# A change to a kernel

A Trainium2 kernel in raw Bass. Each change is traced through the code before it is run; then its result is given, and at the end why.

## The inputs

From the reference program:

~~~python
D_MODEL = 1024
BATCH = 1
SEQ = 1024
DEPTH = 1
CTX_LEN = 256
GRID_W = 64
DN_HEADS = 4
DN_DK = 128
DN_DV = 128
SSM_HEADS = 8
SSM_P = 64
SSM_N = 128
SSM_G = 2
CHUNK = 64
CONV_K = 3
N_EXPERTS = 16
EC_CAPACITY_FACTOR = 2
D_EXPERT = 512
EPS = 1e-6
DN_QK = DN_HEADS * DN_DK
DN_VW = DN_HEADS * DN_DV
SSM_DI = SSM_HEADS * SSM_P
SSM_BC = SSM_G * SSM_N
D_MIX = DN_VW + SSM_DI
CONV_SPLITS = (DN_QK, DN_QK, DN_VW, SSM_DI, SSM_BC, SSM_BC)
CONV_CH = sum(CONV_SPLITS)
REST_SPLITS = (DN_VW, SSM_DI, 2 * DN_HEADS, 2 * DN_HEADS, 2 * SSM_HEADS)
D_IN_PROJ = CONV_CH + sum(REST_SPLITS)
kernel_name = "hybrid_dit_deltanet_ssd_ecmoe"
_drawn_inputs = setup_inputs
def setup_inputs(seed: int = 0) -> dict:
    key = jax.random.key(seed)
    ks = jax.random.split(key, 24)
    f32 = jnp.float32
    def nrm(k, shape, scale):
        return jax.random.normal(k, shape, f32) * scale
    def a_log(k, shape):
        return jnp.log(jax.random.uniform(k, shape, f32, 1.0, 16.0))
    def dt_bias(k, shape):
        dt = jnp.exp(jax.random.uniform(k, shape, f32, float(np.log(1e-3)), float(np.log(1e-1))))
        return dt + jnp.log(-jnp.expm1(-dt))
    return {
        "x": nrm(ks[0], (BATCH, SEQ, D_MODEL), 1.0),
        "c": nrm(ks[1], (BATCH, D_MODEL), 1.0),
        "ctx": nrm(ks[2], (BATCH, CTX_LEN, D_MODEL), 1.0),
        "c_ctx": nrm(ks[3], (D_MODEL,), 1.0),
        "ada_w": nrm(ks[4], (DEPTH, D_MODEL, 6 * D_MODEL), 0.3 * D_MODEL ** -0.5),
        "ada_b": nrm(ks[5], (DEPTH, 6 * D_MODEL), 0.02),
        "norm_g": 1.0 + nrm(ks[6], (DEPTH, 4, D_MODEL), 0.1),
        "w_in": nrm(ks[7], (DEPTH, D_MODEL, D_IN_PROJ), D_MODEL ** -0.5),
        "conv_w": nrm(ks[8], (DEPTH, CONV_CH, CONV_K, CONV_K), 1.0 / CONV_K),
        "conv_b": nrm(ks[9], (DEPTH, CONV_CH), 0.02),
        "dn_A_log": a_log(ks[10], (DEPTH, 2, DN_HEADS)),
        "dn_dt_bias": dt_bias(ks[11], (DEPTH, 2, DN_HEADS)),
        "dn_norm_g": 1.0 + nrm(ks[12], (DEPTH, DN_DV), 0.1),
        "ssm_A_log": a_log(ks[13], (DEPTH, 2, SSM_HEADS)),
        "ssm_dt_bias": dt_bias(ks[14], (DEPTH, 2, SSM_HEADS)),
        "ssm_D": 1.0 + nrm(ks[15], (DEPTH, SSM_HEADS), 0.1),
        "ssm_norm_g": 1.0 + nrm(ks[16], (DEPTH, SSM_DI), 0.1),
        "w_out": nrm(ks[17], (DEPTH, D_MIX, D_MODEL), D_MIX ** -0.5),
        "router_w": nrm(ks[18], (DEPTH, D_MODEL, N_EXPERTS), D_MODEL ** -0.5),
        "exp_w_gate": nrm(ks[19], (DEPTH, N_EXPERTS, D_MODEL, D_EXPERT), D_MODEL ** -0.5),
        "exp_w_up": nrm(ks[20], (DEPTH, N_EXPERTS, D_MODEL, D_EXPERT), D_MODEL ** -0.5),
        "exp_w_down": nrm(ks[21], (DEPTH, N_EXPERTS, D_EXPERT, D_MODEL), D_EXPERT ** -0.5),
    }
def setup_inputs(seed=0):
    import zlib
    import numpy as np
    out = dict(_drawn_inputs(seed))
    spreads = {}
    factors = {'ctx': 31.077,
     'c_ctx': 33.638,
     'conv_b': 3.783,
     'dn_A_log': 3.173,
     'dn_norm_g': 3.249,
     'ssm_D': 30.134,
     'ssm_A_log': 3.371,
     'ssm_dt_bias': 2.968,
     'ssm_norm_g': 3.802}
    for name, (base, spread) in spreads.items():
        noise = np.random.default_rng([zlib.crc32(name.encode()), seed]).standard_normal(out[name].shape)
        drawn = base * np.exp(spread * noise) if base else spread * noise
        out[name] = jnp.asarray(drawn.astype(out[name].dtype))
    for name, factor in factors.items():
        out[name] = (out[name] * factor).astype(out[name].dtype)
    return out
~~~

## The kernel

This version passes the check below. Parts that the changes do not touch are left out, as marked.

~~~python
from contextlib import ExitStack
import concourse.bass as bass
from concourse import mybir
P = 128
F32 = mybir.dt.float32
U32 = mybir.dt.uint32
ALU = mybir.AluOpType
ACT = mybir.ActivationFunctionType
AX = mybir.AxisListType
EPS = 1e-6
NEG = -1.0e30
def hybrid_block(nc, x, c, ctx, c_ctx, ada_w, ada_b, norm_g, w_in, conv_w, conv_b, dn_A_log, dn_dt_bias,
                 dn_norm_g, ssm_A_log, ssm_dt_bias, ssm_D, ssm_norm_g, w_out, router_w,
                 exp_w_gate, exp_w_up, exp_w_down, out):
    T, D = x.shape[1:]
    TC = ctx.shape[1]
    DN_H, DK, SSM_H, SSM_P, SSM_G, GW = 4, 128, 8, 64, 2, 64
    KD = D // P
    NL, NC = T // P, TC // P
    NT = NL + NC
    TA = T + TC
    E_N, F = exp_w_gate.shape[1], exp_w_gate.shape[3]
# ... lines 23 to 28 left out
    HPG = SSM_H // SSM_G
# ... lines 30 to 54 left out
    with ExitStack() as es:
# ... lines 56 to 58 left out
        def sem(name):
            if name not in sems:
                sems[name] = es.enter_context(nc.semaphore(name))
            return sems[name]
        ident = sb("ident", [P, P])
        ones = sb("ones", [P, P])
        cum_mask = sb("cum_mask", [P, 2, P])
# ... lines 66 to 89 left out
        AREA = 49664
        arena = sb("arena", [P, AREA])
        at = [0]
# ... lines 93 to 102 left out
        BT = take(SSM_G * TA).rearrange("p (h t) -> p h t", h=SSM_G)
# ... lines 104 to 145 left out
        kst = [arena[:, XT0 + i * NT * P:XT0 + (i + 1) * NT * P].rearrange("p (t n) -> p t n", t=NT) for i in range(2)]
        def square(ap):
            return ap.rearrange("p (j i) -> p j i", i=BL)
        yo_f = arena[:, VT0:VT0 + 3072].rearrange("p (d f) -> p d f", d=3)
        z_f = arena[:, VT0 + 3072:VT0 + 6144].rearrange("p (d f) -> p d f", d=3)
        kb_f = arena[:, XT0 + 2560:XT0 + 3584]
        kb1_f = arena[:, XT0 + 3584:XT0 + 4608]
        kbc_f = ctmp[:, 0:1024]
        x1_f = arena[:, STG0:STG0 + 1024]
# ... lines 155 to 157 left out
        zbuf = [cacc[i][:, 0:T] for i in range(2)]
        ztok = [ctmp[:, 0:T].rearrange("p (t n) -> p t n", t=NL), arena[:, 48128:48128 + T].rearrange("p (t n) -> p t n", t=NL)]
        ps = [es.enter_context(nc.psum_tensor(f"ps{i}", [P, 512], F32)) for i in range(8)]
# ... lines 161 to 169 left out
        for i in range(DN_H):
            tiles.append((OFF_K + i * P, "k", i, True))
        for i in range(SSM_G):
            tiles.append((OFF_B + i * P, "B", i, True))
        for i in range(DN_H):
            tiles.append((OFF_Q + i * P, "q", i, False))
        for i in range(SSM_G):
            tiles.append((OFF_C + i * P, "C", i, False))
        for i in range(QK // P):
            tiles.append((OFF_Z + i * P, "zd", i, False))
        for i in range(DI // P - 1):
            tiles.append((OFF_Z + QK + i * P, "zs", i, False))
        for i in range(QK // P):
            tiles.append((OFF_V + i * P, "v", i, True))
        for i in range(DI // P):
            tiles.append((OFF_X + i * P, "x", i, True))
        tiles.append((OFF_Z + QK + DI - P, "zs", DI // P - 1, False))
# ... lines 187 to 198 left out
        XG = [(0, 4), (4, 4), (8, 2)]
# ... lines 200 to 203 left out
        jobs = [[] for _ in range(NM + 1)]
# ... lines 205 to 211 left out
        jobs[1].append(("sums", 0, 0))
# ... lines 213 to 215 left out
        for i in range(SSM_G):
# ... lines 217 to 238 left out
        lnb, lnp = (arena[:, XT0 + 2560 + i * 80:XT0 + 2560 + (i + 1) * 80].rearrange("p (t h) -> p t h", t=NT) for i in range(2))
        nG = ga
        beta_f = beta[:].rearrange("p t d h -> p t (d h)")
        def heads(ap, h=DN_H):
            return ap.rearrange("p (h n) -> p h n", h=h)
# ... lines 244 to 247 left out
        def bh(ap, h=DN_H):
            return ap.unsqueeze(1).to_broadcast([P, h, ap.shape[1]])
        def cols(t, n=1):
            return slice(t * P, (t + n) * P)
        at[0] = W0
        L4 = DN_H * P
        E, AT, G32, G64, kgT, qgT, QE, ktail, R, U, S = ([] for _ in range(11))
        E8, xw, hs, ost, XY = ([] for _ in range(5))
        for d in range(2):
            both = take(L4)
            G32.append(both[:, 0:DN_H * BL].rearrange("p (h n) -> p h n", h=DN_H))
            G64.append(both[:, DN_H * BL:3 * DN_H * BL].rearrange("p (h n) -> p h n", h=DN_H))
            if d == 0:
                aside = [take(L4).rearrange("p (h n) -> p h n", h=DN_H) for _ in range(2)]
            else:
                at[0] += 2 * L4
            for lst in (kgT, qgT):
                lst.append(take(L4).rearrange("p (h n) -> p h n", h=DN_H))
            if d == 1:
                at[0] = W0 + KD * TA + KD * P
                for lst in (E, AT):
                    for _ in range(2):
                        lst.append(take(L4).rearrange("p (h n) -> p h n", h=DN_H))
                for _ in range(3):
                    XY.append(take(2 * L4).rearrange("p (x n) -> p x n", n=P))
                QE.append(aside[0])
                ktail.append(aside[1])
            for lst in (QE, ktail, R, U, S) if d == 0 else (R, U, S):
                lst.append(take(L4).rearrange("p (h n) -> p h n", h=DN_H))
            E8.append(take(SSM_H * P).rearrange("p (h n) -> p h n", h=SSM_H))
            at[0] += DI
            for lst in (xw, hs):
                lst.append(take(DI).rearrange("p (h n) -> p h n", h=SSM_H))
            OST1 = at[0]
            ost.append(take(QK + DI))
        for _ in range(2):
            E.append(take(L4).rearrange("p (h n) -> p h n", h=DN_H))
        assert at[0] <= 49152
        def e_of(step):
            d, n = step
            return E[2 * (n % 2) + d]
        DN, SM = slice(0, DN_H), slice(DN_H, GD)
        TOP, HALF = slice(0, P - BL), P // 2
        A_R = ((TOP, slice(BL, P)), (slice(0, P), TOP))
        def quarter(b):
            return slice(b * BL, (b + 1) * BL)
        def half(b):
            return slice(b * HALF, (b + 1) * HALF)
        PAIRS = (((0, 1), (2, 3)), ((1, 0), (3, 2)))
        FROM, INTO = (half(0), half(1)), (half(1), half(0))
        def xy_of(d, n):
            return XY[0] if d == 0 else XY[1 + n % 2]
# ... lines 300 to 306 left out
        NS = NT
        LAST = NS - 1
        steps = [(s % 2, s // 2) for s in range(2 * NS)]
        def turn(d, n):
            return 2 * n - 1 + d
# ... lines 312 to 319 left out
        def lat(step):
            return step is not None and step[1] >= NC
        def nl(step):
            return step[1] - NC
        d_uses = []
        for step in steps:
            if lat(step):
# ... lines 327 to 342 left out
        def hold(bank, n):
            steady = cum_mask[:].rearrange("p d n -> p (d n)")
            for _ in range(n):
# ... lines 346 to 351 left out
        def near(n, ds):
            for h in range(DN_H):
                for k in range(2):
                    for d in ds:
                        a, b = PAIRS[d][k]
                        last = nc.tensor.matmul(heads(bA[d][:])[quarter(b), h, 0:BL], AT[d][quarter(a), h, quarter(b)],
# ... lines 358 to 361 left out
        def pe_scan(pe):
# ... lines 363 to 382 left out
            def block_pairs(n):
                pe.wait_ge(sem("s_wq"), phase(n, 1))
                for h in range(DN_H):
                    for k in range(2):
                        for d in range(2):
                            a, b = PAIRS[d][k]
                            mm(heads(bA[d][:])[quarter(a), h, 0:BL], G32[d][quarter(b), h, :], y_of(d, n)[quarter(b), h, quarter(b)],
                               start=True, stop=True)
                for h in range(DN_H):
                    for d in range(2):
                        a, b = PAIRS[d][d]
                        last = mm(heads(bA[d][:])[quarter(b), h, BL:2 * BL], y_of(d, n)[quarter(b), h, quarter(b)],
# ... lines 395 to 403 left out
            def block_halves(n):
                pe.wait_ge(sem("s_wq"), phase(n, 3))
                for h in range(DN_H):
                    for d in range(2):
                        last = mm(heads(bA[d][:])[FROM[d], h, HALF:P], G64[d][INTO[d], h, :],
                                  y_of(d, n)[INTO[d], h, INTO[d]], start=True, stop=True)
                last.then_inc(sem("s_blk"), 1)
            def solve(step):
# ... lines 412 to 416 left out
                else:
                    rhs = heads(vtok[:, tile_of(step), :])
# ... lines 419 to 421 left out
            def outputs_s(step):
                d, n = step
                pe.wait_ge(sem("s_qg"), turn(d, nl(step) + 1))
                if nl(step) > 0:
                    pe.wait_ge(sem("s_o"), turn(d, nl(step)))
                for h in range(DN_H):
                    mm(out_of(d, h), qgT[d][:, h, :], S[d][:, h, :], start=(h == 0), stop=False)
            def outputs_u(step):
                d, n = step
                pe.wait_ge(sem("s_u"), turn(d, n + 1))
                pe.wait_ge(sem("s_qe"), turn(d, nl(step) + 1))
# ... lines 433 to 440 left out
            def from_state(step):
# ... lines 442 to 445 left out
                for g in range(SSM_G):
                    last = mm(D_[:, g * 256:(g + 1) * 256], CT[:, g, cols(t)],
                              flat(hs[d][:, g * HPG:(g + 1) * HPG, :]), start=True, stop=True)
                last.then_inc(sem("s_fs"), 1)
            def from_chunk(step):
                d, n = step
                D_ = state_bank("ydiag", step)
                pe.wait_ge(sem("s_sc"), turn(d, nl(step) + 1))
                x_ = heads(xtok[:, tile_of(step), :], SSM_H)
                for h in range(SSM_H):
                    for rows in (half(0), half(1)):
                        last = mm(D_[rows, h * SSM_P:(h + 1) * SSM_P], E8[d][:, h, rows], x_[:, h, :],
                                  start=True, stop=True)
                last.then_inc(sem("s_fc"), 1)
            def to_state(step):
# ... lines 461 to 464 left out
                for g in range(SSM_G):
                    last = mm(D_[:, g * 256:(g + 1) * 256], Btok[:, t, g * P:(g + 1) * P],
                              flat(xw[d][:, g * HPG:(g + 1) * HPG, :]), start=True, stop=True)
                last.then_inc(sem("s_ts"), 1)
            for s in range(-1, 2 * NS):
# ... lines 470 to 477 left out
                if lat(own):
# ... lines 479 to 481 left out
                if lat(own):
# ... lines 483 to 487 left out
                if lat(own):
# ... lines 489 to 495 left out
                if lat(own):
# ... lines 497 to 507 left out
                last = nc.scalar.activation(e_of(step)[:, h, :], e_of(step)[:, h, :], ACT.Exp,
                                            bias=nG[:, tile_of(step), d, h:h + 1])
            last.then_inc(sem("s_ee"), 1)
        def act_scan(act):
            a = nc.scalar.activation
            def decay8(step):
                d, n = step
                act.wait_ge(sem("s_d8"), turn(d, nl(step) + 1))
                for h in range(SSM_H):
                    g = DN_H + h
                    last = a(E8[d][:, h, :], E8[d][:, h, :], ACT.Exp, bias=nG[:, tile_of(step), d, g:g + 1])
                last.then_inc(sem("s_e8"), 1)
            def tail_k(step):
                d, n = step
                t = tile_of(step)
                act.wait_ge(sem(f"ld_kt{d}"), 16 * (n + 1))
# ... lines 524 to 528 left out
            def near_out(n):
                act.wait_ge(sem("s_blk"), phase(n, 1))
                for d in range(2):
                    last = a(G32[d], heads(bA[d][:])[:, :, 0:BL], ACT.Copy)
                last.then_inc(sem("s_wq"), 1)
            def pairs_out(n):
                act.wait_ge(sem("s_blk"), phase(n, 2))
                for d in range(2):
                    a_, b = PAIRS[d][d]
                    minus(x_of(d, n)[quarter(b), :, quarter(a_)], heads(bA[d][:])[quarter(b), :, BL:2 * BL])
                    for a_, b in PAIRS[d]:
                        last = minus(y_of(d, n)[quarter(a_), :, quarter(b)], heads(bA[d][:])[quarter(a_), :, 0:BL])
                last.then_inc(sem("s_wq"), 1)
            def far_out(n):
                act.wait_ge(sem("s_blk"), phase(n, 3))
                for d in range(2):
                    last = a(G64[d][INTO[d]], heads(bA[d][:])[INTO[d], :, HALF:P], ACT.Copy)
                last.then_inc(sem("s_wq"), 1)
            def halves_out(n):
                act.wait_ge(sem("s_blk"), phase(n, 4))
                for d in range(2):
                    last = minus(y_of(d, n)[FROM[d], :, INTO[d]], heads(bA[d][:])[FROM[d], :, HALF:P])
                last.then_inc(sem("s_wq"), 1)
            for s in range(-2, 2 * NS):
                own = steps[s] if s >= 0 else None
                nxt = steps[s + 1] if -1 <= s < 2 * NS - 1 else None
# ... lines 555 to 559 left out
                if own:
                    d, _ = own
                    act.wait_ge(sem("s_xr"), turn(d, own[1] + 1))
                    a(U[d], heads(bB[d][:]), ACT.Copy).then_inc(sem("s_u"), 1)
# ... lines 564 to 571 left out
                if lat(own):
                    d, _ = own
                    if nl(own) > 0:
                        act.wait_ge(sem(f"st_o{d}"), 16 * nl(own))
                    act.wait_ge(sem("s_op"), turn(d, nl(own) + 1))
                    a(ost[d][:, 0:QK], bC[d][:], ACT.Copy).then_inc(sem("s_o"), 1)
                if n is not None:
                    far_out(n)
                if lat(nxt):
                    decay8(nxt)
                if n is not None:
                    halves_out(n)
                if nxt and nxt[1] < LAST:
                    tail_k(nxt)
        def masked(out, d, n):
            return nc.vector.tensor_tensor(out, out, bh(neg_mask[:, d, :], n), ALU.add)
        def mask_dn(dve, step):
            d, n = step
            dve.wait_ge(sem(f"ld_e{d}"), 16 * (n + 1))
            masked(e_of(step), d, DN_H).then_inc(sem("s_de"), 1)
        def dve_scan(dve, link):
            v = nc.vector
            def mask_ssm(step):
                d, n = step
                dve.wait_ge(sem(f"ld_e8{d}"), 16 * (nl(step) + 1))
                masked(E8[d], d, SSM_H).then_inc(sem("s_d8"), 1)
            def block_a(step):
                d, n = step
                dve.wait_ge(sem(f"ld_at{d}"), 16 * (n + 1))
                dve.wait_ge(sem("s_ee"), turn(d, n + 1))
                at_ = region(AT[d], A_R[d])
                v.tensor_tensor(at_, at_, region(e_of(step), A_R[d]), ALU.mult).then_inc(sem("s_at"), 1)
            def rest(step):
# ... lines 605 to 607 left out
            def new_s(step):
# ... lines 609 to 613 left out
                else:
                    for h in range(DN_H):
                        last = v.scalar_tensor_tensor(S[d][:, h, :], S[d][:, h, :], eGt[:, t, d, h:h + 1],
                                                      bB[d][:, h * P:(h + 1) * P], ALU.mult, ALU.add)
                last.then_inc(sem("s_s"), 1)
            def new_hs(step):
# ... lines 620 to 622 left out
                if n == 0:
                    last = v.tensor_copy(flat(hs[d]), D_[:])
                else:
                    dve.wait_ge(sem("s_hg"), turn(d, n))
                    last = v.tensor_tensor(flat(hs[d]), flat(hs[d]), D_[:], ALU.add)
                last.then_inc(sem("s_hs"), 1)
            def y_off(step):
                d, n = step
                dve.wait_ge(sem("s_fs"), turn(d, nl(step) + 1))
                if nl(step) > 0:
                    dve.wait_ge(sem(f"st_o{d}"), 16 * nl(step))
                v.tensor_tensor(heads(ost[d][:, QK:QK + DI], SSM_H), heads(d_bank("yoff", step)[:], SSM_H),
                                bc(eG[:, tile_of(step), d, SM], SSM_P), ALU.mult).then_inc(sem("s_yoff"), 1)
            def y_diag(step):
                d, n = step
                dve.wait_ge(sem("s_fc"), turn(d, nl(step) + 1))
                dve.wait_ge(sem("s_yoff"), turn(d, nl(step) + 1))
                v.tensor_tensor(ost[d][:, QK:QK + DI], ost[d][:, QK:QK + DI], d_bank("ydiag", step)[:], ALU.add)\
                    .then_inc(sem("s_yd"), 1)
            def scores(step):
                d, n = step
                t = tile_of(step)
                dve.wait_ge(sem("s_e8"), turn(d, nl(step) + 1))
                for g in range(SSM_G):
                    hh = slice(g * HPG, (g + 1) * HPG)
                    last = v.tensor_tensor(E8[d][:, hh, :], E8[d][:, hh, :], bh(BT[:, g, cols(t)], HPG), ALU.mult)
                last.then_inc(sem("s_sc"), 1)
            for s in range(-2, 2 * NS):
                own = steps[s] if s >= 0 else None
                nxt = steps[s + 1] if -1 <= s < 2 * NS - 1 else None
                two = steps[s + 2] if s + 2 < 2 * NS else None
                three = steps[s + 3] if s + 3 < 2 * NS else None
                four = steps[s + 4] if s + 4 < 2 * NS else None
                if own and own[1] > 0:
                    rest(own)
                if s >= 1 and steps[s - 1][1] < NC:
                    new_s(steps[s - 1])
                    new_hs(steps[s - 1])
                if lat(own):
                    scores(own)
                    y_off(own)
                if lat(nxt):
                    mask_ssm(nxt)
                if s % 2 == 0 and two:
                    block_a(two)
                    block_a(three)
                if s % 2 == 1 and four:
                    mask_dn(dve, three)
                    mask_dn(dve, four)
                if lat(own):
# ... lines 673 to 677 left out
        def pool_scan(pool):
            p = nc.gpsimd
            def with_eg(step):
# ... lines 681 to 683 left out
                if lat(step):
                    if nl(step) > 0:
                        pool.wait_ge(sem("s_op"), turn(d, nl(step)))
                    p.tensor_tensor(qgT[d], qT[:, :, cols(t)], kgT[d], ALU.mult).then_inc(sem("s_qg"), 1)
                    pool.wait_ge(sem("s_qg"), turn(d, nl(step) + 1))
                p.tensor_tensor(kgT[d], kT[:, :, cols(t)], kgT[d], ALU.mult).then_inc(sem("s_kg"), 1)
            def decayed_hs(step):
                d, n = step
                t = tile_of(step)
                if lat(step):
                    pool.wait_ge(sem("s_fs"), turn(d, nl(step) + 1))
                pool.wait_ge(sem("s_hs"), turn(d, n))
                p.tensor_tensor(hs[d], hs[d], bc(eGt[:, t, d, SM], SSM_P), ALU.mult).then_inc(sem("s_hg"), 1)
            def query_e(step):
                d, n = step
                pool.wait_ge(sem(f"ld_qk{d}"), 16 * (nl(step) + 1))
                pool.wait_ge(sem("s_ee"), turn(d, n + 1))
                p.tensor_tensor(QE[d], QE[d], e_of(step), ALU.mult).then_inc(sem("s_qe"), 1)
            def tail_x(step):
# ... lines 703 to 706 left out
                p.tensor_tensor(xw[d], heads(xtok[:, t, :], SSM_H), bc(wtail[:, t, d, SM], SSM_P), ALU.mult)\
# ... lines 708 to 714 left out
            p.memset(flat(XY[0]), 0.0).then_inc(sem("zero"), 1)
            pool.wait_ge(sem("conv"), n_conv(NM))
            for i in (1, 2):
                p.memset(flat(XY[i]), 0.0).then_inc(sem("zero"), 1)
# ... lines 719 to 722 left out
            for s in range(-2, 2 * NS):
                own = steps[s] if s >= 0 else None
                nxt = steps[s + 1] if -1 <= s < 2 * NS - 1 else None
                two = steps[s + 2] if s + 2 < 2 * NS else None
                if nxt and nxt[1] > 0:
                    with_eg(nxt)
                if nxt and nxt[1] < LAST:
                    tail_x(nxt)
                if own and 0 < own[1] < LAST:
                    decayed_hs(own)
                if lat(nxt):
                    query_e(nxt)
        def sp_scan(sp_, last_in):
            def load_e(step):
                d, n = step
                r = (tile_of(step) * 2 + d) * GD
                if n > 0:
                    sp_.wait_ge(sem("s_de"), turn(d, n))
                if n > 1:
# ... lines 742 to 773 left out
            def load_e8(step):
                d, n = step
                if nl(step) > 0:
                    sp_.wait_ge(sem("s_fc"), turn(d, nl(step)))
                r = (tile_of(step) * 2 + d) * GD + DN_H
                sp_.dma_start(flat(E8[d]), g_dram[r:r + SSM_H].rearrange("g p -> (g p)").unsqueeze(0)
                              .to_broadcast([P, SSM_H * P])).then_inc(sem(f"ld_e8{d}"), 16)
            def load_qk(step):
                d, n = step
                if nl(step) > 0:
                    sp_.wait_ge(sem("s_op"), turn(d, nl(step)))
# ... lines 785 to 809 left out
            for s in range(-1, 2 * NS):
# ... lines 811 to 823 left out
                if lat(two):
# ... lines 825 to 830 left out
                if lat(own) and s < 2 * NS - 2:
                    scan_store(sp_, own)
        def scan_store(sp_, step):
            d, n = step
            sp_.wait_ge(sem("s_o"), turn(d, nl(step) + 1))
            sp_.wait_ge(sem("s_yd"), turn(d, nl(step) + 1))
            sp_.dma_start(scan_dram[d, tile_of(step)], ost[d]).then_inc(sem(f"st_o{d}"), 16)
        at[0] = 0
        fb = [take(D) for _ in range(2)]
        bb = [take(D) for _ in range(2)]
        zb_ = [take(DI) for _ in range(2)]
        zt_ = [take(QK).rearrange("p (h n) -> p h n", h=DN_H) for _ in range(2)]
        xr = [take(D) for _ in range(2)]
        mixT = [take(D).rearrange("p (k n) -> p k n", k=KD) for _ in range(2)]
        h2 = [take(D) for _ in range(2)]
        h2T = [take(D).rearrange("p (k n) -> p k n", k=KD) for _ in range(2)]
        rowv = take(3 * D).rearrange("p (r n) -> p r n", r=3)
        assert at[0] <= XT0
        at[0] = W0
        x2 = take(NL * D).rearrange("p (t n) -> p t n", t=NL)
        E2, TH = 2 * E_N, T // 2
        tk = take(4 * P).rearrange("p (r n) -> p r n", r=4)
        WO0 = at[0]
# ... lines 854 to 856 left out
        sq, rs, sm = ([take(8) for _ in range(2)] for _ in range(3))
        rwide = take(KD * BL).rearrange("p (k n) -> p k n", k=KD)
        lparts = [take(P) for _ in range(2)]
        fold2 = take(BL)
        lbias = take(E_N)
        rcol = arena[:, 49152:49152 + 4 * KD].rearrange("p (r k) -> p r k", r=4)
        assert at[0] <= OST1
# ... lines 864 to 866 left out
        topi = take(P).bitcast(U32)[0:E2, 0:CAP]
        two = take(4 * E2).rearrange("p (r n) -> p r n", r=4)
        pick = take(2 * E_N).rearrange("p (r n) -> p r n", r=2)
        same = take(P)
        idxT = take(E_N).bitcast(U32)
        gateT = take(E_N)
        lmax = take(NL)
        at[0] = 0
        ew = []
        for _ in range(2):
            wg = take(KD * F).rearrange("p (k n) -> p k n", k=KD)
            wu = take(KD * F).rearrange("p (k n) -> p k n", k=KD)
            wd = take(KF * D).rearrange("p (k n) -> p k n", k=KF)
            ew.append((wg, wu, wd))
        NX = 4
        xs = [take(D) for _ in range(2)]
        assert at[0] <= W0
        at[0] = WO0
        xs += [take(D) for _ in range(NX - 2)]
        xsT = [take(D).rearrange("p (k n) -> p k n", k=KD) for _ in range(2)]
        hid = [take(F) for _ in range(2)]
        hidT = [take(F).rearrange("p (k n) -> p k n", k=KF) for _ in range(2)]
        ye = [take(D) for _ in range(2)]
        assert at[0] <= WO0 + KD * D
        gu_bank = (2, 6)
        def down_bank(e):
            return gu_bank[EL % 2] if e == E_N - 1 else 4
        LE = 2
        EL = E_N - LE
        yt = arena[:, 0:NL * D].rearrange("p (t n) -> p t n", t=NL)
        assert NL * D == 2 * KD * F and EL % 2 == 0
        x2r, yr = (xs[EL % NX - 2], xs[EL % NX - 1]), (xs[EL % NX], xs[EL % NX + 1])
        assert NX == 4 and EL % NX == 2
# ... lines 900 to 908 left out
        out_rows = out.rearrange("a t d -> (a t) d")
# ... lines 910 to 917 left out
        def sp_tail(sp_):
# ... lines 919 to 925 left out
            def load(t):
# ... lines 927 to 931 left out
                for dst, src in ((fb[s], scan_dram[0, o]), (bb[s], scan_dram[1, o]), (zb_[s], z_dram[o]),
                                 (zt_[s], zt_dram[:, :, cols(o)].rearrange("h e t -> e h t"))):
# ... lines 934 to 971 left out
            sp_.wait_ge(sem("y_sc"), 16 * EL)
            sp_.wait_ge(sem("gu"), 2 * EL + 2)
# ... lines 974 to 982 left out
            sp_.wait_ge(sem("out_rows"), 16 * LE)
        def pe_tail(pe):
# ... lines 985 to 1065 left out
            pe.wait_ge(sem("route"), 2)
# ... lines 1067 to 1071 left out
            pe.wait_ge(sem("route"), 3)
# ... lines 1073 to 1075 left out
            pe.wait_ge(sem("route"), 5)
            tr(ps[1][:, 0:P], pick[:, 1, E_N - 1:E_N].to_broadcast([P, P]), ident[:]).then_inc(sem("affps"), 1)
# ... lines 1078 to 1103 left out
            def down(e):
# ... lines 1105 to 1107 left out
                if e == E_N - 1:
                    pe.wait_ge(sem("hid"), EL + 1)
# ... lines 1110 to 1133 left out
            pe.wait_ge(sem("ye"), EL + 1)
# ... lines 1135 to 1137 left out
        def act_tail(act):
# ... lines 1139 to 1220 left out
            act.wait_ge(sem("route"), 1)
# ... lines 1222 to 1224 left out
            def xs_copy(e, h):
# ... lines 1226 to 1228 left out
                a(xsT[e % 2][:, 4 * h:4 * h + 4, :], heads(ps[0][:]), ACT.Copy).then_inc(sem("xsT"), 1)
# ... lines 1230 to 1239 left out
            for e in range(E_N + 1):
# ... lines 1241 to 1245 left out
                if e >= 1:
                    act.wait_ge(sem("hidps"), e)
                    a(hidT[(e - 1) % 2], heads(ps[1][:]), ACT.Copy).then_inc(sem("hidT"), 1)
# ... lines 1249 to 1252 left out
            act.wait_ge(sem("down"), EL + 1)
            act.wait_ge(sem("y_sc"), 16 * (EL - 1))
# ... lines 1255 to 1266 left out
        def dve_tail(dve, link):
# ... lines 1268 to 1299 left out
            def back_sum(t):
                s = t % 2
                dve.wait_ge(sem("bsq"), 5 * t + 2)
                v.tensor_tensor(sm[s][:, 2:3], sm[s][:, 0:1], sm[s][:, 1:2], ALU.add).then_inc(sem("msum"), 1)
            def back_x2(t):
# ... lines 1305 to 1313 left out
                v.tensor_tensor(x2[:, ORD[t], :], x2[:, ORD[t], :], xr[s], ALU.add).then_inc(sem("x2"), 1)
# ... lines 1315 to 1323 left out
            def logits(t):
                dve.wait_ge(sem("lsum"), t + 1)
                o = ORD[t]
                v.scalar_tensor_tensor(aff[:, o % 4 * 2 + o // 4, :], ps[6][:, P:P + E_N], sm[t % 2][:, 3:4], lbias,
                                       ALU.mult, ALU.add).then_inc(sem("lcopy"), 1)
# ... lines 1329 to 1333 left out
            link(v.tensor_tensor(fold2, ident[:, 0:BL], ident[:, BL:2 * BL], ALU.add))
            for q in range(2, NB):
                link(v.tensor_tensor(fold2, fold2, ident[:, q * BL:(q + 1) * BL], ALU.add))
# ... lines 1337 to 1347 left out
            for t in range(NL + 1):
# ... lines 1349 to 1356 left out
                if 1 <= t < NL:
                    back_h2(t - 1)
                    link(h2_scaled(t - 1))
                    v.tensor_tensor(h2[(t - 1) % 2], h2[(t - 1) % 2], rowv[:, 2, :], ALU.add).then_inc(sem("h2"), 1)
# ... lines 1361 to 1367 left out
            link(v.reduce_max(lmax, aff, AX.X))
            v.tensor_tensor(aff, aff, bc(lmax, E_N), ALU.subtract).then_inc(sem("route"), 1)
            dve.wait_ge(sem("lexp"), 1)
            link(v.reduce_sum(lmax, aff, AX.X))
            link(v.reciprocal(lmax, lmax))
            v.tensor_tensor(aff, aff, bc(lmax, E_N), ALU.mult).then_inc(sem("route"), 1)
# ... lines 1374 to 1385 left out
            v.tensor_copy(topvr, topv[:, ::-1]).then_inc(sem("route"), 1)
# ... lines 1387 to 1390 left out
            v.tensor_tensor(pick[:, 0], va, vb, ALU.is_ge)
            link(v.scalar_tensor_tensor(pick[:, 1], ia, float(TH), ib, ALU.subtract, ALU.subtract))
            link(v.tensor_tensor(pick[:, 1], pick[:, 1], pick[:, 0], ALU.mult))
            link(v.scalar_tensor_tensor(pick[:, 1], pick[:, 1], float(TH), ib, ALU.add, ALU.add))
            v.tensor_copy(idxT, pick[:, 1]).then_inc(sem("route"), 1)
            v.tensor_tensor(gateT, va, vb, ALU.max).then_inc(sem("route"), 1)
            dve.wait_ge(sem("route"), 5)
            def scaled(i, src):
                dve.wait_ge(sem("ysq"), 2 * RANK.index(i) + 2)
                link(v.reciprocal(rstd[:, i:i + 1], rstd[:, i:i + 1]))
                return v.scalar_tensor_tensor(src, src, rstd[:, i:i + 1], row5, ALU.mult, ALU.mult)
            dve.wait_ge(sem("affps"), 3)
            v.tensor_scalar(same, ps[1][:, 0:P], pick[:, 1, EL:EL + 1], None, ALU.is_equal)
            for e in range(E_N + 1):
                if e < E_N:
                    s = e % 2
                    dve.wait_ge(sem("sg"), e + 1)
                    dve.wait_ge(sem("gu"), 2 * e + 2)
                    v.tensor_tensor(hid[s], hid[s], ps[gu_bank[s] + 1][:], ALU.mult).then_inc(sem("hid"), 1)
                if 1 <= e < E_N - 1:
# ... lines 1411 to 1416 left out
            def row_done(i):
                link(scaled(NL + i, yr[i]))
                dve.wait_ge(sem(f"xs_in{EL % NX - 2 + i}"), 16 * (E_N // NX + 1))
                v.tensor_tensor(yr[i], yr[i], x2r[i], ALU.add).then_inc(sem("fin"), 1)
            scaled(0, yt[:, 0, :]).then_inc(sem("fin"), 1)
            scaled(1, yt[:, 1, :]).then_inc(sem("fin"), 1)
            dve.wait_ge(sem("ye"), EL + 1)
            dve.wait_ge(sem(f"xs_in{EL % NX}"), 16 * (E_N // NX + 1))
            v.tensor_tensor(yr[0], yr[0], ye[EL % 2], ALU.add).then_inc(sem("rows"), 1)
# ... lines 1426 to 1428 left out
            dve.wait_ge(sem(f"xs_in{EL % NX + 1}"), 16 * (E_N // NX + 1))
            for h in range(2):
                hs_ = slice(h * 512, (h + 1) * 512)
                ins = v.scalar_tensor_tensor(yr[1][:, hs_], ps[down_bank(E_N - 1) + h][:], gateT[:, E_N - 1:E_N], yr[1][:, hs_],
                                             ALU.mult, ALU.add)
            link(ins)
            dve.wait_ge(sem("affps"), 4)
            for h in range(2):
                hs_ = slice(h * 512, (h + 1) * 512)
                ins = v.tensor_tensor(yr[1][:, hs_], yr[1][:, hs_], ps[4 + h][:], ALU.add)
            ins.then_inc(sem("rows"), 1)
            for t in range(N_ACC, NL):
                link(scaled(t, yt[:, t, :]))
                v.tensor_tensor(yt[:, t, :], yt[:, t, :], x2[:, t, :], ALU.add).then_inc(sem("fin"), 1)
            for i in range(LE):
                row_done(i)
        def pool_tail(pool):
            p = nc.gpsimd
            scan_over(pool)
            for t in range(NL):
                if t == NL - 1:
                    pool.wait_ge(sem("h2"), NL)
                    p.tensor_tensor(h2[t % 2], h2[t % 2], rowv[:, 2, :], ALU.add).then_inc(sem("h2"), 1)
# ... lines 1452 to 1454 left out
            pool.wait_ge(sem("route"), 5)
# ... lines 1456 to 1458 left out
            def gather(e):
                p.indirect_dma_start(xs[e % NX], None, h2_dram,
                                     bass.IndirectOffsetOnAxis(ap=idxT[:, e:e + 1], axis=0))\
# ... lines 1462 to 1464 left out
            def rows_in(dst, src, e, k):
                pool.wait_ge(sem("xsps"), 2 * (E_N - NX + k + 1))
                p.indirect_dma_start(dst, None, src, bass.IndirectOffsetOnAxis(ap=idxT[:, e:e + 1], axis=0))\
                    .then_inc(sem(f"xs_in{k}"), 16)
            def added(t):
                pool.wait_ge(sem("fin"), t + 1)
                pool.dma_start(out_t[t], yt[:, t, :], accum_op=ALU.add).then_inc(sem("out"), 16)
            for e in range(EL):
# ... lines 1473 to 1475 left out
                if e == EL - 1:
                    pool.wait_ge(sem("x2_out"), 16 * NL)
                    for i in range(LE):
                        rows_in(x2r[i], out_rows, EL + i, EL % NX - 2 + i)
# ... lines 1480 to 1482 left out
                p.indirect_dma_start(y_dram, bass.IndirectOffsetOnAxis(ap=idxT[:, e:e + 1], axis=0), ye[e % 2], None,
                                     compute_op=ALU.add).then_inc(sem("y_sc"), 16)
            pool.wait_ge(sem("y_sc"), 16 * EL)
            for i in range(LE):
                rows_in(yr[i], y_dram, EL + i, EL % NX + i)
            for i in range(LE):
                pool.wait_ge(sem(f"xs_in{i}"), 16 * (E_N // NX + 1))
            for t in range(N_ACC):
                added(t)
            pool.wait_ge(sem("out"), 16 * N_ACC)
            pool.wait_ge(sem("out_full"), 16 * (NL - N_ACC))
            for i in range(LE):
                pool.wait_ge(sem("fin"), NL + i + 1)
                if i > 0:
                    pool.wait_ge(sem("out_rows"), 16 * i)
                p.indirect_dma_start(out_rows, bass.IndirectOffsetOnAxis(ap=idxT[:, EL + i:EL + i + 1], axis=0), yr[i], None)\
                    .then_inc(sem("out_rows"), 16)
        N_C1 = 13
        GRP = P // BL
        block = es.enter_context(nc.Block())
        small = [(vrows[V_C:V_CC, :], c.rearrange("a (j p) -> (a j) p", p=P)),
                 (vrows[V_CC:V_AB, :], c_ctx.rearrange("(j p) -> j p", p=P)),
                 (vrows[V_AB:V_NG, :], ada_b.rearrange("a (j p) -> (a j) p", p=P)),
                 (vrows[V_NG:V_CB, :], norm_g.rearrange("a b (j p) -> (a b j) p", p=P)),
# ... lines 1507 to 1527 left out
        def _(sp_):
# ... lines 1529 to 1557 left out
            def batch_out():
                sp_.wait_ge(sem("blk_dve"), 3)
                for d, pp in enumerate((CTX0, CTX1)):
                    x_lat, x_ctx = (z_f[:, 0], z_f[pp, 2]) if d == 0 else (x1_f, xc1_f[pp])
                    for x_, lat, ctx_ in ((0, x_lat, x_ctx), (1, yo_f[:, d], yo_f[pp, 2])):
                        sp_.dma_start(xy_dram[d, 0:NL, x_].rearrange("t h b f -> t (h b) f"), lat).then_inc(sem("xy_out"), 16)
# ... lines 1564 to 1583 left out
            for m in range(NM):
# ... lines 1585 to 1594 left out
                for kind, i, part in (jobs[mj] if mj >= 0 else []):
# ... lines 1596 to 1605 left out
                    elif kind == "ktok" and part == len(XG) - 1:
                        sp_.wait_ge(sem("aux_used"), AUX[(kind, i, part)] + 1)
                        sp_.dma_start(kt_dram[:, :, cols(i)].rearrange("t p c -> p t c"), kst[i % 2])\
                            .then_inc(sem(f"turned_out{i % 2}"), 16)
                    elif kind == "kk":
# ... lines 1611 to 1613 left out
                        for b in range(NB):
                            rows = slice(BL * b, BL * (b + 1))
                            sp_.dma_start(kb_dram[i, :, b].rearrange("h (j i) -> j h i", i=BL),
                                          heads(stage[st])[rows, :, rows]).then_inc(sem(f"stg_out{st}"), 16)
# ... lines 1618 to 1635 left out
        def _(pool):
            p = nc.gpsimd
            chain = [0]
            def link(ins):
                chain[0] += 1
                ins.then_inc(sem("pool_chain"), 1)
                pool.wait_ge(sem("pool_chain"), chain[0])
# ... lines 1643 to 1645 left out
            p.memset(cum_mask[:], 1.0).then_inc(sem("c1"), 1)
# ... lines 1647 to 1693 left out
        def _(pe):
# ... lines 1695 to 1716 left out
            def x_turned(g):
                t0, nt = XG[g]
                pe.wait_ge(sem("xn"), t0 + nt)
# ... lines 1720 to 1754 left out
            def do_jobs(m, which):
                for job in jobs[m][which]:
# ... lines 1757 to 1796 left out
                    elif kind == "tok":
                        pe.wait_ge(sem("silu"), n_conv(i) + 1)
                        src = BT[:, tiles[i][2], :] if tiles[i][1] == "B" else ctmp
                        t0, nt = XG[part]
# ... lines 1801 to 1806 left out
                    elif kind == "ktok":
                        pe.wait_ge(sem("silu"), i + 1)
                        t0, nt = XG[part]
# ... lines 1810 to 1857 left out
        def _(act):
# ... lines 1859 to 1873 left out
            for g, (t0, nt) in list(enumerate(XG))[1:]:
                for k in range(KD):
                    n = g * KD + k
                    act.wait_ge(sem("vT"), 2 + n + 1)
                    a(hT[:, k, t0 * P:(t0 + nt) * P], ps[XB[n % len(XB)]][:, 0:nt * P], ACT.Copy).then_inc(sem("head_a"), 1)
# ... lines 1879 to 1931 left out
            def take_jobs(m):
                for job in jobs[m]:
# ... lines 1934 to 1954 left out
                    elif kind == "tok":
                        t0, nt = XG[part]
# ... lines 1957 to 1971 left out
                    elif kind == "ktok":
                        t0, nt = XG[part]
# ... lines 1974 to 2037 left out
        def _(dve):
            chain = [0]
            def link(ins):
                chain[0] += 1
                ins.then_inc(sem("dve_chain"), 1)
                dve.wait_ge(sem("dve_chain"), chain[0])
# ... lines 2044 to 2075 left out
            for half, j0, j1, bank in ((0, 0, 12, ps[1]), (1, 12, 16, ps[3])):
# ... lines 2077 to 2082 left out
                v.scalar_tensor_tensor(gain1[:, k0:k1], mods[:, KD + k0:KD + k1, :], 1.0,
                                       vcols[:, V_NG + k0:V_NG + k1].unsqueeze(2).to_broadcast([P, k1 - k0, 2]),
                                       ALU.add, ALU.mult).then_inc(sem("vcols"), 1)
# ... lines 2086 to 2095 left out
            def gates_first():
# ... lines 2097 to 2099 left out
                for d in range(2):
                    a0, t0 = 2 * DN_H + d * DN_H, 4 * DN_H + d * SSM_H
# ... lines 2102 to 2111 left out
                v.tensor_scalar(lnp, beta_f, 1.0, None, ALU.add).then_inc(sem("lnb"), 1)
# ... lines 2113 to 2115 left out
                v.tensor_scalar(Gf, gbf, 1.0, None, ALU.add).then_inc(sem("g_dve"), 1)
# ... lines 2117 to 2272 left out
~~~

## The check

Each version is built for the chip and then run in the instruction-level simulator with its race detector on. The run must end, and the outputs must be finite and agree with the reference within bounds. A version can fail by a data race, a semaphore race, a deadlock, NaN or inf, wrong values, a read of memory that it has not written, or a refusal by the build. The simulator fills memory that was never written with NaN and refuses most reads of bytes that still belong to an earlier tile.

## Change 1, to the kernel above

~~~diff
--- before.py
+++ after.py
@@ -252,7 +252,7 @@
         at[0] = W0
         L4 = DN_H * P
         E, AT, G32, G64, kgT, qgT, QE, ktail, R, U, S = ([] for _ in range(11))
-        E8, xw, hs, ost, XY = ([] for _ in range(5))
+        E8, xw, hs, ost, XY, CB1G1 = ([] for _ in range(6))
         for d in range(2):
             both = take(L4)
             G32.append(both[:, 0:DN_H * BL].rearrange("p (h n) -> p h n", h=DN_H))
@@ -260,6 +260,7 @@
             if d == 0:
                 aside = [take(L4).rearrange("p (h n) -> p h n", h=DN_H) for _ in range(2)]
             else:
+                CB1G0 = at[0]
                 at[0] += 2 * L4
             for lst in (kgT, qgT):
                 lst.append(take(L4).rearrange("p (h n) -> p h n", h=DN_H))
@@ -275,6 +276,7 @@
             for lst in (QE, ktail, R, U, S) if d == 0 else (R, U, S):
                 lst.append(take(L4).rearrange("p (h n) -> p h n", h=DN_H))
             E8.append(take(SSM_H * P).rearrange("p (h n) -> p h n", h=SSM_H))
+            CB1G1.append(at[0])
             at[0] += DI
             for lst in (xw, hs):
                 lst.append(take(DI).rearrange("p (h n) -> p h n", h=SSM_H))
@@ -287,6 +289,16 @@
             d, n = step
             return E[2 * (n % 2) + d]
         DN, SM = slice(0, DN_H), slice(DN_H, GD)
+        HL = NL // 2
+        cb_d1 = [(0, 0, NL, arena[:, CB1G0:CB1G0 + NL * P]),
+                 (1, 0, HL, arena[:, CB1G1[0]:CB1G1[0] + HL * P]),
+                 (1, HL, NL, arena[:, CB1G1[1]:CB1G1[1] + HL * P])]
+        def cb_of(d, g, t):
+            if d == 0:
+                return BT[:, g, cols(t)]
+            for g_, t0, t1, ap in cb_d1:
+                if g_ == g and t0 <= t < t1:
+                    return ap[:, cols(t - t0)]
         TOP, HALF = slice(0, P - BL), P // 2
         A_R = ((TOP, slice(BL, P)), (slice(0, P), TOP))
         def quarter(b):
@@ -512,7 +524,7 @@
             a = nc.scalar.activation
             def decay8(step):
                 d, n = step
-                act.wait_ge(sem("s_d8"), turn(d, nl(step) + 1))
+                act.wait_ge(sem(f"ld_e8{d}"), 16 * (nl(step) + 1))
                 for h in range(SSM_H):
                     g = DN_H + h
                     last = a(E8[d][:, h, :], E8[d][:, h, :], ACT.Exp, bias=nG[:, tile_of(step), d, g:g + 1])
@@ -591,10 +603,6 @@
             masked(e_of(step), d, DN_H).then_inc(sem("s_de"), 1)
         def dve_scan(dve, link):
             v = nc.vector
-            def mask_ssm(step):
-                d, n = step
-                dve.wait_ge(sem(f"ld_e8{d}"), 16 * (nl(step) + 1))
-                masked(E8[d], d, SSM_H).then_inc(sem("s_d8"), 1)
             def block_a(step):
                 d, n = step
                 dve.wait_ge(sem(f"ld_at{d}"), 16 * (n + 1))
@@ -643,9 +651,11 @@
                 d, n = step
                 t = tile_of(step)
                 dve.wait_ge(sem("s_e8"), turn(d, nl(step) + 1))
+                if nl(step) == 0:
+                    dve.wait_ge(sem("s_cb"), 1)
                 for g in range(SSM_G):
                     hh = slice(g * HPG, (g + 1) * HPG)
-                    last = v.tensor_tensor(E8[d][:, hh, :], E8[d][:, hh, :], bh(BT[:, g, cols(t)], HPG), ALU.mult)
+                    last = v.scalar_tensor_tensor(E8[d][:, hh, :], E8[d][:, hh, :], 1.0, bh(cb_of(d, g, t), HPG), ALU.min, ALU.mult)
                 last.then_inc(sem("s_sc"), 1)
             for s in range(-2, 2 * NS):
                 own = steps[s] if s >= 0 else None
@@ -661,8 +671,6 @@
                 if lat(own):
                     scores(own)
                     y_off(own)
-                if lat(nxt):
-                    mask_ssm(nxt)
                 if s % 2 == 0 and two:
                     block_a(two)
                     block_a(three)
@@ -732,6 +740,16 @@
                     decayed_hs(own)
                 if lat(nxt):
                     query_e(nxt)
+                if s == 0:
+                    for g, t0, t1, ap in cb_d1:
+                        last = p.tensor_tensor(ap.rearrange("p (t n) -> p t n", n=P), heads(BT[:, g, cols(t0, t1 - t0)], t1 - t0),
+                                               bh(cum_mask[:, 1, :], t1 - t0), ALU.mult)
+                    last.then_inc(sem("s_cbm"), 1)
+                    pool.wait_ge(sem("s_cbm"), 1)
+                    for g in range(SSM_G):
+                        cb0 = heads(BT[:, g, 0:T], NL)
+                        last = p.tensor_tensor(cb0, cb0, bh(cum_mask[:, 0, :], NL), ALU.mult)
+                    last.then_inc(sem("s_cb"), 1)
         def sp_scan(sp_, last_in):
             def load_e(step):
                 d, n = step
~~~

### Trace

1. Hunks in order.
 - List hunk: adds `CB1G1`.
 - `CB1G0 = at[0]` records the 2*L4 gap of d=1. `CB1G1.append(at[0])` records the DI gap of each d. No address moves.
 - `cb_d1`/`cb_of`: three arena views and a selector. d=0 reads BT, d=1 reads the views.
 - `decay8`: waits on `ld_e8{d}` in place of `s_d8`.
 - `mask_ssm` and its call are removed, and with them the only printed increment of `s_d8`.
 - `scores`: waits for `s_cb`, then min with 1.0 and multiply by `cb_of`.
 - Pool at s == 0: three masked copies, `s_cbm`, two in-place masks of BT, `s_cb`.

2. Sizes. L4 = 512, so the d=1 gap is 1024 floats and `CB1G0 + NL*P` needs 8*128 = 1024. DI = 512 and HL*P = 4*128 = 512. All three views fill their gaps exactly.

3. Do the gaps overlap a live scan buffer? Relative to W0, d=0 takes 512 + 1024 (aside) + 1024 (kgT, qgT) + 2560 + E8 1024 = 6144, so view (1,0..4) is 6144..6656 and xw[0] starts at 6656. With xw, hs and ost, d=0 ends at 8704. For d=1, `both` ends at 9216, the view is 9216..10240, and kgT/qgT run to 11264, which equals KD*TA + KD*P = 10240 + 1024. Then E/AT 2048, XY 3072, R/U/S 1536 and E8 1024 reach 18944. The last view is 18944..19456 and xw[1] follows. No printed scan name lies in the gaps.

4. Do earlier tenants still use those bytes? The first two views lie in the first KD*TA = 10240 floats from W0, whose former contents the printed lines do not name; a size of KD*TA fits hT. Pool has passed `pool.wait_ge(sem("conv"), n_conv(NM))`, and before the new block it runs `tail_x` at s=-1 and s=0, whose writes go to xw[0] (6656) and xw[1] (19456), directly beside two of the views. The waits in front of those writes, and the four lines before the Pool loop, are left out. The new writes follow them on Pool's queue, so they inherit every wait Pool has taken. The view at 9216 has no such neighbour, so it rests on those waits alone. No printed line shows a conflict.

5. Is BT complete when Pool masks it? BT holds the score products that `scores` multiplies. The B and C tiles come 5th-6th and 11th-12th in `tiles`, while the z, v and x tiles come later. Pool's wait is for the last conv tile, long after C. The job that writes the products is left out, so this ordering is only indirect, but the distance is many tiles.

6. Does anyone else need unmasked BT? `to_state` reads Btok and `from_state` reads CT. The printed `tok` job reads BT in the earlier phase. In the scan only `scores` reads it. Columns 0:T are the latent tiles: `scan_dram` and `xy_dram` place latents at 0..NL, and `cols(t)` indexes the same way. The context columns stay untouched.

7. Order within the Pool block. The copies read BT for g=0 (t 0..8), g=1 (0..4) and g=1 (4..8). Only the last increments `s_cbm`, and Pool waits for 1 before overwriting BT. The Trainium skill (GPSIMD Engine Reference) says consecutive Pool instructions are no barrier between Q7 cores, but a core starts N+1 after finishing its share of N, and an instruction completes when all eight are done. Every operand here has the same partitions, so the third completion covers the first two. The two in-place ops touch different g, and `s_cb` on the last covers both.

8. Does DVE wait correctly? `nl(step) == 0` holds for steps (0,2) and (1,2), s = 4 and 5. Both wait `s_cb` >= 1, incremented once. Later steps follow on DVE's own queue, and nothing rewrites the views in the scan. A cycle? Pool's block at s=0 waits only for its own `s_cbm`, so it adds no dependence on DVE.

9. E8 handshakes. First trip, d=0: the load gives `ld_e80` = 16, ACT waits 16*(0+1), exp increments `s_e8`, and DVE waits turn(0,1) = 1. Middle, n=5 (nl 3): ACT waits 64. The fourth load was issued after `s_fc` >= turn(d,3), which follows `s_sc`, `s_e8` and ACT's previous wait. Last, nl 7: 128. One load is in flight per semaphore, so no partial count can be met by another transfer. DVE's next access follows ACT through `s_e8`. Could an unprinted line still wait for `s_d8`? That cannot be settled here; its two printed users have gone.

10. Numbers. Before, -1e30 was added ahead of Exp. Now the excluded half is exp of a positive difference. `ssm_A_log` is scaled by 3.371, so A can reach 16^3.371, about 11000. `ssm_dt_bias` is scaled by 2.968, at most about -6.7, giving dt about 0.001 before the projection term. Up to about 14 per token over 128 tokens passes 88, so +inf can appear in E8. Does it reach an output? `ALU.min` with 1.0 comes first and gives 1, then the mask factor 0 gives 0. The inf itself is never multiplied by 0. A simulator that objects to an inf inside E8 would stop here. The check as stated requires finite outputs, so this is a residual risk.

11. Does min harm kept entries? Kept exponents are G_i - G_j <= 0 on decaying sums. Printed `from_chunk` uses raw xtok, so a ln dt term may sit in the bias; with dt far below 1 the value still stays at or under 1. A diagonal rounding above 1 would be cut by an ulp only.

12. Is the mask the right triangle? `cum_mask` is [P, 2, P], memset to 1.0 and then shaped in omitted lines. As the stationary operand of a cumulative sum, it has entry (j,i) = 1 where j feeds i. E8 has j on partitions (bias per partition, stationary in `from_chunk`) and i along the free axis: the same orientation, inclusive diagonal and d index. `hold` views it whole, which does not change it.

13. Legality. Pool operands are all SBUF, and the in-place op has equal patterns. `scalar_tensor_tensor` gets 3-D SBUF operands, an immediate and a broadcast, all starting at partition 0, so the different-quadrant hang clause does not apply. `heads(BT[:, g, cols(t0, n)], n)` splits n*128 into n by 128. `cb_of` finds t=3 in the first half of g=1 and t=4 at offset 0 of the second.

14. Tail reuse. WO0 = W0+8704, so the view at 9216 is later inside the w_out range, and small tail tiles may reach 18944. Their overwrite must follow the last `scores`. Neighbouring E8, kgT and AT bytes need late waits too, and `s_fc` and `s_yd` both follow it in the dependency chain. The loading waits are left out and nothing printed breaks this.

15. Weighing. No certain fault was found. Remaining risks, in order: an objection to inf in E8, an omitted wait that fails to cover an old tenant or tail load of the gaps, and a stray `s_d8` wait. The riskiest new access is DVE's multiply by masked scores after an unmasked Exp, closed by `ALU.min, ALU.mult` and `dve.wait_ge(sem("s_cb"), 1)`. The forecast is a pass.

Verdict before the run: it passes the check (chance of passing: 72 in 100).

### Result

The version produced NaN or inf.

~~~text
NonfiniteError: dt.float32@arena_set+32640:[[49664, 128], [1, 128]]_acted has 7283 nonfinite elements, 44.451904296875%
~~~

## Why change 1 failed

Another version passed the same check. Against the failing version (the hunks that bear on the fault; 8 others are left out):

~~~diff
--- before.py
+++ after.py
@@ -524,7 +512,7 @@
             a = nc.scalar.activation
             def decay8(step):
                 d, n = step
-                act.wait_ge(sem(f"ld_e8{d}"), 16 * (nl(step) + 1))
+                act.wait_ge(sem("s_d8"), turn(d, nl(step) + 1))
                 for h in range(SSM_H):
                     g = DN_H + h
                     last = a(E8[d][:, h, :], E8[d][:, h, :], ACT.Exp, bias=nG[:, tile_of(step), d, g:g + 1])
@@ -603,6 +591,10 @@
             masked(e_of(step), d, DN_H).then_inc(sem("s_de"), 1)
         def dve_scan(dve, link):
             v = nc.vector
+            def mask_ssm(step):
+                d, n = step
+                dve.wait_ge(sem(f"ld_e8{d}"), 16 * (nl(step) + 1))
+                masked(E8[d], d, SSM_H).then_inc(sem("s_d8"), 1)
             def block_a(step):
                 d, n = step
                 dve.wait_ge(sem(f"ld_at{d}"), 16 * (n + 1))
@@ -651,11 +643,9 @@
                 d, n = step
                 t = tile_of(step)
                 dve.wait_ge(sem("s_e8"), turn(d, nl(step) + 1))
-                if nl(step) == 0:
-                    dve.wait_ge(sem("s_cb"), 1)
                 for g in range(SSM_G):
                     hh = slice(g * HPG, (g + 1) * HPG)
-                    last = v.scalar_tensor_tensor(E8[d][:, hh, :], E8[d][:, hh, :], 1.0, bh(cb_of(d, g, t), HPG), ALU.min, ALU.mult)
+                    last = v.tensor_tensor(E8[d][:, hh, :], E8[d][:, hh, :], bh(BT[:, g, cols(t)], HPG), ALU.mult)
                 last.then_inc(sem("s_sc"), 1)
             for s in range(-2, 2 * NS):
                 own = steps[s] if s >= 0 else None
@@ -671,6 +661,8 @@
                 if lat(own):
                     scores(own)
                     y_off(own)
+                if lat(nxt):
+                    mask_ssm(nxt)
                 if s % 2 == 0 and two:
                     block_a(two)
                     block_a(three)
~~~

The message names an activation result. With `W0` = 26624, bounded on both sides by `assert at[0] <= 49152` (22528 floats of scan buffers above it) and `assert at[0] <= W0` (24576 + 2048), arena offset 32640 is 26624 + 5120 + 7*128. That is `E8[0]`, head 7, written by the `ACT.Exp` in `decay8`.

The change removed `masked(E8[d], d, SSM_H)`, which added `neg_mask` before the Exp. Entries in the excluded triangle now hold a positive difference of cumulative decays, and above about 88 an fp32 exp overflows. A strict triangle of 128 has 8128 entries; 7283 of 16384 are nonfinite, so likely 845 near the diagonal stayed finite. The checker stops at that write, before `ALU.min` or the masked scores run.

The deciding rule comes from the message, which rejects an intermediate tensor, and from the check's list of failures, which names "NaN or inf" without limiting it to outputs. The repair restores `mask_ssm`, its call and the `s_d8` wait, so excluded exponents are hugely negative and exp gives 0. That is a cure. The scores multiply reads BT in its old form again; the Pool hunk that masked BT is not among the printed ones.

On a chip (not run), the code would turn +inf into 1 by `ALU.min` and then into 0 by the masked factor. Only the checker appears to object.

The trace in hindsight. Step 10 went wrong. It derived the overflow, "+inf can appear in E8", and then closed it with "The check as stated requires finite outputs, so this is a residual risk". The check's own list of failures has "NaN or inf" as a separate item, without the word output, and the message shows that it covers an intermediate. Asking where the clamp stands would have settled it: `ALU.min` is in the DVE instruction after `s_e8`, while the infinity is written by the ACT instruction before it.

The inputs gave the size: about 14 per token at the extreme passes 88 within seven tokens of distance, so most of a 128 by 128 triangle can overflow. `neg_mask` ahead of the Exp was the protection, and step 1 listed its removal only as a lost `s_d8` increment. Step 15 then ranked this risk first and still forecast a pass.

The trace named no certain second fault. The stray `s_d8` wait it feared cannot arise in the passing version, which increments that semaphore again. The layout sums of step 3 hold.

To carry over. When a mask is moved from before an Exp to after it, bound the exponent of the entries that used to be masked, using the scaled inputs. If it can pass about 88, the activation's own output is nonfinite and this check fails there, whatever a later min and zero factor do.
